# A change to a kernel

A Trainium2 kernel in raw Bass. Each change is traced through the code before it is run; then its result is given, and at the end why.

## The inputs

From the reference program:

~~~python
D_MODEL = 1024
BATCH = 1
SEQ = 1024
DEPTH = 1
DEC_BATCH = 8
DEC_SEQ = 1
PAST_LEN = 1024
PAGE_SIZE = 128
CHUNK = 128
A_GROUPS = 8
A_GROUP_DIM = 64
A_WIDTH = A_GROUPS * A_GROUP_DIM
HEAD_DIM = 64
HEADS_PER_GROUP = 4
DILATION_GROUPS = ((128, 1), (512, 4), (2048, 16))
N_DGROUPS = len(DILATION_GROUPS)
B_QK_WIDTH = N_DGROUPS * HEADS_PER_GROUP * HEAD_DIM
B_OUT_WIDTH = HEADS_PER_GROUP * HEAD_DIM
ROPE_THETA = 10000.0
IN_SPLITS = (A_WIDTH, 2 * A_WIDTH, 2 * A_WIDTH + B_QK_WIDTH, 2 * A_WIDTH + 2 * B_QK_WIDTH,
             2 * A_WIDTH + 3 * B_QK_WIDTH, 2 * A_WIDTH + 3 * B_QK_WIDTH + D_MODEL)
IN_WIDTH = 2 * A_WIDTH + 3 * B_QK_WIDTH + 2 * D_MODEL
N_EXPERT_GROUPS = 4
EXPERTS_PER_GROUP = 8
N_EXPERTS = N_EXPERT_GROUPS * EXPERTS_PER_GROUP
TOP_K = 2
D_EXPERT = 512
MOE_BLOCK = 128
EPS = 1e-6
kernel_name = 'gated_gmlp_dilated_swa_hiermoe_step'
~~~

The reference program's inputs, by name, type and shape:

~~~text
x_prompt: float32 [1, 1024, 1024]
x_sample: float32 [8, 1, 1024]
cache_kv_g0: float32 [1, 8, 128, 2, 4, 64]
cache_kv_g1: float32 [1, 8, 512, 2, 4, 64]
cache_kv_g2: float32 [1, 8, 1024, 2, 4, 64]
norm1_g: float32 [1, 1024]
w_in: float32 [1, 1024, 5376]
b_in: float32 [1, 5376]
a_ln_g: float32 [1, 512]
a_ln_b: float32 [1, 512]
w_spatial: float32 [1, 8, 128, 128]
b_spatial: float32 [1, 8, 128]
w_a_proj: float32 [1, 512, 1024]
w_b_proj: float32 [1, 256, 1024]
w_o: float32 [1, 1024, 1024]
norm2_g: float32 [1, 1024]
w_group_router: float32 [1, 1024, 4]
b_group_router: float32 [1, 4]
w_expert_router: float32 [1, 1024, 32]
b_expert_router: float32 [1, 32]
w_gate: float32 [1, 32, 1024, 512]
w_up: float32 [1, 32, 1024, 512]
w_down: float32 [1, 32, 512, 1024]
final_norm_g: float32 [1024]
~~~

## The kernel

This version passes the check below. Parts that the changes do not touch are left out, as marked.

~~~python
from contextlib import ExitStack, contextmanager
import numpy as np
import concourse.bass as bass
from concourse import mybir
from concourse.alu_op_type import AluOpType as ALU
ACT = mybir.ActivationFunctionType
F32 = mybir.dt.float32
F32R = mybir.dt.float32r
I32 = mybir.dt.int32
X = mybir.AxisListType.X
P = 128
D = 1024
KD = D // P
# ... lines 14 to 31 left out
NE = 32
# ... lines 33 to 36 left out
NBMAX = NE + 2 * TOK // BLK
NONE = 1 << 12
assert NONE > 2 * TOK
CW = 256
# ... lines 41 to 102 left out
def build(nc, a, out):
    ctx = ExitStack()
    with ctx:
# ... lines 106 to 109 left out
        def sem_b(name):
            return ctx.enter_context(nc.semaphore(name))
# ... lines 112 to 123 left out
        class Region:
            def __init__(self, at, end=top):
                self.at, self.end = at, end
            def __call__(self, name, shape, dt=F32):
                size = int(np.prod(shape[1:])) * 4
                t = nc.alloc_sbuf_tensor_at(name, shape, dt, offset=self.at)
                self.at += (size + 31) // 32 * 32
                assert self.at <= self.end, (name, self.at, self.end)
# ... lines 132 to 143 left out
        hh_at = keep.at
# ... lines 145 to 147 left out
        raw_at = r0.at
# ... lines 149 to 151 left out
        r1_at = r0.at
        psum = ctx.enter_context(nc.psum_tensor("psum", [P, 8, 512], F32))
        def bank(i):
            return psum[:, i, :]
        def chain_of(eng, s):
            n = [0]
            def link(ins):
                n[0] += 1
                ins.then_inc(s, 1)
                eng.wait_ge(s, n[0])
# ... lines 162 to 172 left out
        u_at = r1.at
        uT = r1("u_T", [P, 4, TOK])
        r1b_at = r1.at
# ... lines 176 to 254 left out
        def wait_evicted(eng, i):
            if i in DPOS:
                eng.wait_ge(s_z, DPOS[i] + 1)
            else:
                eng.wait_ge(s_fm, i - len(EVICT_DVE) + 1)
# ... lines 260 to 263 left out
        with nc.Block() as block:
# ... lines 265 to 377 left out
            def _(act):
                def h_hi(t):
                    r = rows(t)
                    act.wait_ge(s_hT, t + 1)
                    for half in range(2):
                        src = bank(3 + 2 * (t % 2) + half).rearrange("p (k q) -> p k q", k=4)[:, :, 0:r]
                        nc.scalar.copy(hh[:, 4 * half:4 * half + 4, t * P:t * P + r], src).then_inc(s_hh, 1)
# ... lines 385 to 398 left out
                nc.scalar.copy(bcol[:], bank(0)[:, 0:ZW // P]).then_inc(s_bcol, 1)
                def split_hi(c):
                    act.wait_ge(s_w[c % 2], 16 * (c // 2 + 1))
                    if c >= 2:
                        act.wait_ge(s_pj, FIRST_STEP[c - 1])
                    nc.scalar.activation(wh[:, c % 2].rearrange("p k n -> p (k n)"),
                                         raw[:, c % 2].rearrange("p k n -> p (k n)"),
                                         ACT.Copy).then_inc(s_wh, 1)
                norm_root(1)
                h_hi(0)
                split_hi(0)
                h_hi(1)
                for i in range(NSTEP + 3):
# ... lines 412 to 414 left out
                    if i < NSTEP and i == SPLIT_AT[STEPS[i][0]]:
                        split_hi(STEPS[i][0] + 1)
# ... lines 417 to 424 left out
                    if i >= 2 and i - 2 in TPOS:
# ... lines 426 to 430 left out
                        nc.scalar.copy(place_cols(dst[:], g, t),
                                       by_residue(bank(2)[:, 0:2 * P].rearrange("p (a q) -> p a q", a=2), g)) \
                            .then_inc(s_qk, 1)
                    if i >= 1 and i - 1 in AT_STEP:
                        b = AT_STEP[i - 1]
                        act.wait_ge(s_pT, b + 1)
                        nc.scalar.copy(probT[:, 0:H, :].rearrange("p a q -> p (a q)"), bank(5)).then_inc(s_pTa, 1)
# ... lines 438 to 453 left out
            def _(dve):
# ... lines 455 to 458 left out
                def split_lo(c):
                    dve.wait_ge(s_wh, c + 1)
                    nc.vector.tensor_tensor(wl[:, c % 2].rearrange("p k n -> p (k n)"),
                                            raw[:, c % 2].rearrange("p k n -> p (k n)"),
                                            wh[:, c % 2].rearrange("p k n -> p (k n)").bitcast(F32),
                                            ALU.subtract).then_inc(s_wl, 1)
                def h_lo(t):
                    r = rows(t)
                    for half in range(2):
                        dve.wait_ge(s_hh, 2 * t + half + 1)
                        src = bank(3 + 2 * (t % 2) + half).rearrange("p (k q) -> p k q", k=4)[:, :, 0:r]
                        cols = slice(t * P, t * P + r)
                        ks = slice(4 * half, 4 * half + 4)
                        nc.vector.tensor_tensor(hl[:, ks, cols], src, hh[:, ks, cols].bitcast(F32),
                                                ALU.subtract).then_inc(s_hl, 1)
# ... lines 474 to 484 left out
                split_lo(0)
                h_lo(1)
                for i in range(NSTEP + 3):
                    if i + 2 < TILES:
                        norm_rows(i + 2)
                    if i < NSTEP and i == SPLIT_AT[STEPS[i][0]]:
                        split_lo(STEPS[i][0] + 1)
# ... lines 492 to 669 left out
        assert r2c.at <= r3b.at
        glo_at = r3b.at
        glo = r3b("gate_logits_out", [P, 2, TOK])
        cmb_at = r3b.at
# ... lines 674 to 679 left out
        assert rm.at <= r3b.at
# ... lines 681 to 685 left out
        qb = Region(r3b.at)("sample_q_rows", [P, NS, HW])
# ... lines 687 to 695 left out
        assert r3.at >= r1_at + 2 * TOK * 4
# ... lines 697 to 774 left out
        def split_lo_chunk(dve, u):
            c = NC1 + u
            dve.wait_ge(s_wh, c + 1)
            nc.vector.tensor_tensor(wl[:, c % 2].rearrange("p k n -> p (k n)"),
                                    raw[:, c % 2].rearrange("p k n -> p (k n)"),
                                    wh[:, c % 2].rearrange("p k n -> p (k n)").bitcast(F32),
                                    ALU.subtract).then_inc(s_wl, 1)
# ... lines 782 to 799 left out
        def gate_logits(act, steps):
            for s in steps:
# ... lines 802 to 805 left out
                nc.scalar.copy(glo[:, f % 2, j * TC:(j + 1) * TC], gate_bank(s)).then_inc(s_gl, 1)
# ... lines 807 to 811 left out
        def load_unit(sp, u):
            cols = slice((u // 2) * CW, (u // 2 + 1) * CW)
            w = wa_v if u % 2 == 0 else wb_v
            sp.dma_start(abr[:, 0:proj_k(u)], w[:, :, cols]).then_inc(s_ab, 16)
        def unit_hi(act, u):
# ... lines 817 to 819 left out
            nc.scalar.copy(abh[:, u % 2, 0:proj_k(u)], abr[:, 0:proj_k(u)]).then_inc(s_abh, 1)
        def unit_lo(dve, u):
            dve.wait_ge(s_abh, u + 1)
            nc.vector.tensor_tensor(abl[:, u % 2, 0:proj_k(u)], abr[:, 0:proj_k(u)],
                                    abh[:, u % 2, 0:proj_k(u)].bitcast(F32), ALU.subtract).then_inc(s_abl, 1)
# ... lines 825 to 828 left out
        with nc.Block() as block:
# ... lines 830 to 924 left out
            def _(act):
# ... lines 926 to 933 left out
                def copy_o(t):
                    r = rows(t)
                    cols = slice(t * P, t * P + r)
                    act.wait_ge(s_oT, t + 1)
                    nc.scalar.copy(oh_[:, :, cols], bank(6)[:, 0:2 * r].rearrange("p (a q) -> p a q", a=2)) \
                        .then_inc(s_oh, 1)
                for t in range(TILES):
# ... lines 941 to 943 left out
                    if t < NG:
# ... lines 945 to 957 left out
                        for half in range(2):
                            m = nc.scalar.copy(us[:, 4 * half:4 * half + 4, :].rearrange("p b c -> p (b c)"),
# ... lines 960 to 971 left out
                for half in range(2):
                    nc.scalar.copy(sah[:, 2 * half:2 * half + 2, :], uT[:, 2 * half:2 * half + 2, :]).then_inc(s_sah, 1)
                    gate_logits(act, LAST[1 + half:2 + half])
                gate_logits(act, LAST[3:])
                def wo_hi(c):
                    act.wait_ge(s_wo[c % 2], 16 * (c // 2 + 1))
                    nc.scalar.copy(woh[:, c], raw[:, c % 2]).then_inc(s_woh, 1)
# ... lines 979 to 988 left out
            def _(dve):
# ... lines 990 to 994 left out
                for t in range(TILES):
                    r = rows(t)
                    nc.vector.tensor_scalar(va[0:r, t, :], va[0:r, t, :], mv[0:r, t, 0:1], mv[0:r, t, 1:2],
                                            ALU.subtract, ALU.mult).then_inc(s_nv, 1)
# ... lines 999 to 1006 left out
                for t in range(TILES):
                    r = rows(t)
                    cols = slice(t * P, t * P + r)
                    sa4 = uT[:, :, cols]
# ... lines 1011 to 1052 left out
                def combine(t):
# ... lines 1054 to 1077 left out
                    nc.vector.tensor_tensor(nrm[0:r, 0:n], lo.unsqueeze(1).to_broadcast([r, n, H]), nm,
                                            ALU.subtract).then_inc(s_cdf, 1)
# ... lines 1080 to 1104 left out
                for t in range(TILES + 1):
# ... lines 1106 to 1117 left out
                    if t:
                        r = rows(t - 1)
                        cols = slice((t - 1) * P, (t - 1) * P + r)
                        dve.wait_ge(s_oh, t)
                        nc.vector.tensor_tensor(ol_[:, :, cols], bank(6)[:, 0:2 * r].rearrange("p (a q) -> p a q", a=2),
                                                oh_[:, :, cols].bitcast(F32), ALU.subtract).then_inc(s_ol, 1)
                unit_lo(dve, 0)
                for half in range(2):
                    dve.wait_ge(s_sah, half + 1)
                    ms = slice(2 * half, 2 * half + 2)
                    nc.vector.tensor_tensor(sal[:, ms], uT[:, ms], sah[:, ms].bitcast(F32),
                                            ALU.subtract).then_inc(s_sal, 1)
                def wo_lo(c):
                    dve.wait_ge(s_woh, c + 1)
                    nc.vector.tensor_tensor(wol[:, c], raw[:, c % 2], woh[:, c].bitcast(F32),
                                            ALU.subtract).then_inc(s_wol, 1)
# ... lines 1134 to 1153 left out
            def _(pe):
# ... lines 1155 to 1211 left out
                for s, (u, n, j) in enumerate(GS):
# ... lines 1213 to 1220 left out
                    xh, xl = (sah, sal) if u % 2 == 0 else (oh_, ol_)
                    for k in range(proj_k(u)):
                        for i, (w_, x_) in enumerate(((abh, xh), (abh, xl), (abl, xh))):
# ... lines 1224 to 1241 left out
        UN = 6
        rc_at = (top - 3328) // 64 * 64
        wraw_at = rc_at - UN * 2048 * 4
        wraw = nc.alloc_sbuf_tensor_at("expert_raw", [P, UN, 2048], F32, offset=wraw_at)
        assert r5.at <= wraw_at
# ... lines 1247 to 1249 left out
        ramp = rc("ramps", [P, 4 + NE + 2 * NBMAX + 1 + P])
# ... lines 1251 to 1257 left out
        cmpo = rc("owner_compare", [NE, NBMAX])
        btf = rc("block_table_float", [1, 2, NBMAX])
        R4, R32, RB, R128 = 0, 4, 4 + NE, 4 + NE + NBMAX
# ... lines 1261 to 1263 left out
        oh = rw("chosen_onehots", [P, 2, TILES, NE])
        msk = rw("chosen", [P, TILES, NE])
        msum = rw("chosen_so_far", [P, TILES, NE])
# ... lines 1267 to 1269 left out
        em = rw("expert_logits", [P, NE])
        wmt = rw("weighted_match", [P, NE])
        wm1 = rw("match_max", [P, 1])
        trk = rw("rank_terms", [P, 2, NE])
# ... lines 1274 to 1277 left out
        cm32 = rw("total_compare", [NE, TILES])
        nbc = rw("expert_blocks", [NE, 1])
        nbb = rw("expert_blocks_wide", [NE, P])
        bsum = rw("block_number", [P, 2, TILES])
        rh = Region(r1_at + 4 * 8192, r1_at + 5 * 8192)
        tfb = rh("first_block_terms", [P, TILES, NE])
        ohb = rh("block_onehot", [P, 2, TILES, NBMAX])
        s_fc = sem_b("routing_consts_in")
        s_ui = [sem_b(f"expert_half_in{u}") for u in range(UN)]
        SLOT = [2, 3, 4, 5, 0, 1]
# ... lines 1288 to 1290 left out
        def load_half(sp, u, e):
            src = (gate_v, up_v, down_v)[u // 2]
            sp.dma_start(wraw[:, SLOT[u]].rearrange("p (k n) -> p k n", k=(2 if u >= 4 else 4)),
                         src[bass.ds(e, 1), u % 2].rearrange("o p k n -> (o p) k n")).then_inc(s_ui[u], 16)
# ... lines 1295 to 1323 left out
        weh = ra("expert_hi", [P, UN, 2048], F32R)
        rows_at = ra.at
        xTh = ra("block_T_hi", [P, KD, P], F32R)
        xTl = ra("block_T_lo", [P, KD, P], F32R)
        sil = ra("silu_gate", [P, DE])
        hid = ra("hidden", [P, DE])
        hTh = ra("hidden_T_hi", [P, 4, P], F32R)
        hTl = ra("hidden_T_lo", [P, 4, P], F32R)
        wel = Region(raw_at, r1_at)("expert_lo", [P, UN, 2048], F32R)
# ... lines 1333 to 1339 left out
        NPRE = 6
        ORDER = [NT] + list(range(NT))
        BY_PE = [1, 3, 5]
        BY_DVE = [t for t in ORDER if t not in BY_PE]
        s_c6 = sem_b("vector_chain_routing")
        s_ge = sem_b("group_diff_ready")
        s_gx = sem_b("group_exp_ready")
        s_vd = sem_b("value_diff_ready")
        s_vx = sem_b("value_exp_ready")
        r8x = Region(r7.at, wraw_at)
        xf = r8x("x_rows_final", [P, NPRE, D])
        gfr = r8x("final_norm_row", [P, D])
        r8 = Region(hh_at, r1_at)
        y1 = r8("first_rows", [P, TILES, D])
        y2 = r8("second_rows", [P, TILES, D])
        jk8 = r8("square_junk3", [P, D])
        dg = r8("gate_diagonals", [P, len(BY_PE), 2, P])
        xl = Region(wraw_at + 2 * 2048 * 4)("x_rows_final_rest", [P, TILES - NPRE, D])
        y_rows = [out[0][0, t * P:(t + 1) * P] for t in range(NT)] + [out[1].rearrange("b s d -> (b s) d")]
        def x_row(t):
            return xf[0:rows(t), t, :] if t < NPRE else xl[0:rows(t), t - NPRE, :]
        def summed(t):
            r = rows(t)
            if t in BY_PE:
                n = BY_PE.index(t) % 2
                return psum[0:r, 2 * n:2 * n + 2, :].rearrange("p b c -> p (b c)")
            return y1[0:r, t, :]
        s_dg = sem_b("gate_diagonals_ready")
        s_f1 = sem_b("first_added")
        s_f2 = sem_b("second_added")
        s_fp = sem_b("tile_summed_in_psum")
        s_ms8 = sem_b("squares3_summed")
        s_sq8 = sem_b("root3_ready")
        s_r8 = sem_b("scale3_ready")
        s_fo = sem_b("y_ready")
        s_out = sem_b("y_stored")
        s_gf = sem_b("final_gain_in")
        s_fi = [sem_b(f"expert_rows_in{t}") for t in range(TILES)]
        s_fx = [sem_b(f"x_rows_in_final{t}") for t in range(TILES)]
        s_bt = sem_b("block_table_ready")
# ... lines 1380 to 1385 stand in the diff
        s_xg = sem_b("block_rows_in")
        s_xT = sem_b("block_transposed")
        s_xh = sem_b("block_T_hi_ready")
        s_xl = sem_b("block_T_lo_ready")
        s_si = sem_b("silu_ready")
        s_hd = sem_b("hidden_ready")
        s_hT7 = sem_b("hidden_transposed")
        s_th = sem_b("hidden_T_hi_ready")
        s_tl = sem_b("hidden_T_lo_ready")
        s_xz = sem_b("block_rows_cleared")
        s_y = sem_b("block_out_ready")
        s_yo = sem_b("block_out_stored")
        def expert_of(eng, b):
            if isinstance(b, int) and b == 0:
                return 0
            return eng.value_load(blk[0:1, 0, bass.ds(b, 1)], min_val=0, max_val=NE - 1)
        @contextmanager
        def if_fresh(eng, b):
            if isinstance(b, int) and b == 0:
                yield
            else:
                with eng.If(eng.value_load(blk[0:1, 1, bass.ds(b, 1)], min_val=0, max_val=1) > 0):
                    yield
        def over_blocks(eng, body):
            body(0, 0, 0)
            eng.wait_ge(s_bt, 1)
            n = eng.value_load(nblk[0:1, 0:1], min_val=NE, max_val=NBMAX)
# ... lines 1413 to 1421 stand in the diff
        with nc.Block() as block:
            @block.sync
            def _(sp):
                def load_tile(t):
                    r = rows(t)
                    if t >= 2:
                        sp.wait_ge(s_x2, 2 * (t - 1))
                    sp.dma_start(xo[0:r, t % 2, :], x_rows[t]).then_inc(s_xi[t % 2], 16)
                load_tile(0)
                load_tile(1)
                sp.dma_start(g2row[:], a["norm2_g"][0].partition_broadcast(P)).then_inc(s_rc, 16)
                with nc.allow_non_contiguous_dma(reason="one column per feature tile"):
                    sp.dma_start(g2col[:], a["norm2_g"][0].rearrange("(k p) -> p k", p=P)).then_inc(s_rc, 16)
                sp.dma_start(wr[:, :, 0:4], a["w_group_router"][0].rearrange("(k p) n -> p k n", p=P)).then_inc(s_rc, 16)
                sp.dma_start(wr[:, :, 4:36], a["w_expert_router"][0].rearrange("(k p) n -> p k n", p=P)) \
                    .then_inc(s_rc, 16)
                sp.dma_start(brr[:, 0:4], a["b_group_router"][0].partition_broadcast(P)).then_inc(s_rc, 16)
                sp.dma_start(brr[:, 4:36], a["b_expert_router"][0].partition_broadcast(P)).then_inc(s_rc, 16)
                sp.dma_start(cbef[:], a["c_before"]).then_inc(s_fc, 16)
                sp.dma_start(cone[:], a["c_ones"]).then_inc(s_fc, 16)
                sp.dma_start(ramp[:], a["c_ramp"].partition_broadcast(P)).then_inc(s_fc, 16)
                sp.dma_start(valid[:], a["c_valid"]).then_inc(s_fc, 16)
                sp.dma_start(num[:], a["c_number"].rearrange("p c k t -> p c (k t)")).then_inc(s_fc, 16)
                for t in range(TILES):
                    r = rows(t)
                    if t + 2 < TILES:
                        load_tile(t + 2)
                    if t < 4:
                        load_half(sp, t, 0)
                    sp.wait_ge(s_x2, 2 * (t + 1))
                    sp.dma_start(x2_d[t * P:t * P + r], x2[0:r, t % 2, :]).then_inc(s_x2o[t % 2], 16)
                    sp.wait_ge(s_h2, t + 1)
                    sp.dma_start(h2_d[t * P:t * P + r], h2[0:r, t % 2, :]).then_inc(s_h2o[t % 2], 16)
                for i in range(2):
                    sp.wait_ge(s_x2o[i], 16 * len(range(i, TILES, 2)))
                    sp.wait_ge(s_h2o[i], 16 * len(range(i, TILES, 2)))
                def load(e, halves):
                    for u in halves:
                        sp.wait_ge(s_ul[u // 2], 2 * e - 1 + u % 2)
                        load_half(sp, u, e)
# ... lines 1462 to 1466 left out
                with sp.Fori(3, NE) as e:
                    load(e, range(4))
                    load(e - 1, range(4, UN))
                load(NE - 1, range(4, UN))
                sp.wait_ge(s_bt, 1)
                sp.dma_start(gfr[:], a["final_norm_g"].partition_broadcast(P)).then_inc(s_gf, 16)
                for t in range(TILES):
                    if t == NPRE:
                        sp.wait_ge(s_ul[0], 2 * NE)
                    sp.dma_start(x_row(t), x2_d[t * P:t * P + rows(t)]).then_inc(s_fx[t], 16)
                last2 = sp.value_load(nblk[0:1, 1:2], min_val=NE - 2, max_val=NBMAX - 2)
                sp.wait_ge(s_yo, 16 * last2 + 32)
# ... lines 1479 to 1487 left out
            def _(pool):
# ... lines 1489 to 1496 left out
                def gather(b, buf):
                    if later(b, 2):
                        pool.wait_ge(s_xT, b - 1)
                    if later(b, 1):
                        pool.wait_ge(s_xg, 16 * b)
                    if later(b, 2):
# ... lines 1503 to 1506 left out
                    pool.indirect_dma_start(xg[:, buf], None, h2_d[:, :],
                                            bass.IndirectOffsetOnAxis(ap=idx[:] if later(b, 2) else tab[:, b:b + 1],
                                                                      axis=0),
                                            bounds_check=TOK - 1, oob_is_err=False).then_inc(s_xg, 16)
                def scatter(b):
                    if later(b, 1):
# ... lines 1513 to 1519 left out
                    pool.wait_ge(s_y, count)
# ... lines 1521 to 1523 left out
                def body(b, even, odd):
                    gather(b + 1, 1 - odd)
                    if later(b, 2):
                        scatter(b - 2)
                gather(0, 0)
                last2 = over_blocks(pool, body)
                scatter(last2)
                scatter(last2 + 1)
                pool.wait_ge(s_xg, 16 * last2 + 48)
                pool.wait_ge(s_yo, 16 * last2 + 32)
            @block.scalar
            def _(act):
                def tile_hi(t):
# ... lines 1537 to 1539 left out
                    nc.scalar.copy(mth[:, t % 2, :, 0:r], mrg[:, :, token_cols(t)]).then_inc(s_mth, 1)
# ... lines 1541 to 1548 left out
                def copy_T(t):
# ... lines 1550 to 1553 left out
                    for half in range(2):
                        nc.scalar.copy(h2T[:, t % 2, 4 * half:4 * half + 4, 0:r],
# ... lines 1556 to 1568 left out
                def split_hi(m, b):
                    with if_fresh(act, b):
                        e = expert_of(act, b)
                        for u in (2 * m, 2 * m + 1):
                            act.wait_ge(s_ui[u], 16 * e + 16)
                            if later(b, 1):
                                act.wait_ge(s_um[m], 2 * b - 1 + u % 2)
                            nc.scalar.copy(weh[:, u], wraw[:, SLOT[u]]).then_inc(s_uh[m], 1)
                split_hi(0, 0)
                split_hi(1, 0)
                act.wait_ge(s_ge, 1)
                nc.scalar.activation(ge[:], ge[:], ACT.Exp).then_inc(s_gx, 1)
                act.wait_ge(s_vd, 1)
                nc.scalar.activation(v12[:, 1], v12[:, 1], ACT.Exp).then_inc(s_vx, 1)
                def silu(b):
                    act.wait_ge(s_um[0], 2 * b + 2)
                    if later(b, 1):
                        act.wait_ge(s_hd, b)
                    nc.scalar.activation(sil[:], bank(0), ACT.Silu).then_inc(s_si, 1)
                def rows_hi(b):
                    act.wait_ge(s_xT, b + 1)
                    for half in range(2):
                        nc.scalar.copy(xTh[:, 4 * half:4 * half + 4].rearrange("p k q -> p (k q)"),
                                       bank(2 + half)).then_inc(s_xh, 1)
                def hidden_hi(b):
                    act.wait_ge(s_hT7, b + 1)
                    nc.scalar.copy(hTh[:].rearrange("p k q -> p (k q)"), bank(4)).then_inc(s_th, 1)
                def out_rows(b):
                    act.wait_ge(s_um[2], 2 * b + 2)
                    if later(b, 1):
                        act.wait_ge(s_yo, 16 * b)
                    for half in range(2):
                        nc.scalar.copy(yb[:, 512 * half:512 * half + 512], bank(5 + half)).then_inc(s_y, 1)
                def body(b, even, odd):
                    if later(b, 1):
                        split_hi(0, b)
                        silu(b - 1)
                    rows_hi(b)
                    if later(b, 1):
                        split_hi(1, b)
                    if later(b, 2):
                        out_rows(b - 2)
                    if later(b, 1):
                        hidden_hi(b - 1)
# ... lines 1613 to 1621 stand in the diff
                        nc.scalar.mul(dg[:, n, c, :], ident[:], gate2[:, t, c:c + 1]).then_inc(s_dg, 1)
                for i, t in enumerate(ORDER):
                    r = rows(t)
                    if t in BY_PE:
                        act.wait_ge(s_fp, BY_PE.index(t) + 1)
                    else:
                        act.wait_ge(s_f2, BY_DVE.index(t) + 1)
                    if i:
                        act.wait_ge(s_ms8, i)
                    nc.scalar.activation(jk8[0:r, :], summed(t), ACT.Square,
                                         accum_out=ss[0:r, t:t + 1]).then_inc(s_ms8, 1)
                    act.wait_ge(s_ms8, i + 1)
                    nc.scalar.activation(ss[0:r, t:t + 1], ss[0:r, t:t + 1], ACT.Sqrt, scale=1.0 / D,
                                         bias=eps[0:r, :]).then_inc(s_sq8, 1)
            @block.vector
            def _(dve):
                link = chain_of(dve, s_c5)
                def tile_lo(t):
                    r = rows(t)
                    dve.wait_ge(s_mth, t + 1)
                    nc.vector.tensor_tensor(mtl[:, t % 2, :, 0:r], mrg[:, :, token_cols(t)],
                                            mth[:, t % 2, :, 0:r].bitcast(F32), ALU.subtract).then_inc(s_mtl, 1)
                def add_rows(t):
                    r = rows(t)
                    dve.wait_ge(s_wop, t + 1)
                    dve.wait_ge(s_xi[t % 2], 16 * (t // 2 + 1))
                    if t >= 2:
                        dve.wait_ge(s_x2o[t % 2], 16 * (t // 2))
                        dve.wait_ge(s_h2T, t - 1)
                    for half in range(2):
                        cols = slice(512 * half, 512 * half + 512)
                        nc.vector.tensor_tensor(x2[0:r, t % 2, cols], bank(2 * (t % 2) + half)[0:r, :],
                                                xo[0:r, t % 2, cols], ALU.add).then_inc(s_x2, 1)
                def inverse_root(t):
                    r = rows(t)
                    dve.wait_ge(s_sq5, 2 * t + 2)
                    link(nc.vector.reciprocal(rstd[0:r, t:t + 1], ss[0:r, t:t + 1]))
                def normed(t):
                    r = rows(t)
                    if t >= 2:
# ... lines 1662 to 1665 left out
                def choose(t):
# ... lines 1667 to 1676 left out
                    link(V.tensor_scalar(pen[0:r, :], w4[0:r, :], wm1[0:r, :], 1.0, ALU.is_equal, ALU.subtract))
# ... lines 1678 to 1680 left out
                    for c in range(2):
                        v = v12[0:r, c, t:t + 1]
                        link(V.tensor_reduce(v, em[0:r, :], X, ALU.max))
                        link(V.scalar_tensor_tensor(wmt[0:r, :], em[0:r, :], v, ramp[0:r, R32:R32 + NE],
# ... lines 1685 to 1697 left out
                def place(t):
                    r = rows(t)
                    dve.wait_ge(s_rn, t + 1)
                    V.tensor_tensor(trk[0:r], oh[0:r, :, t, :],
                                    rank_bank(t)[0:r, 0:NE].unsqueeze(1).to_broadcast([r, 2, NE]),
# ... lines 1703 to 1742 left out
                link(V.tensor_tensor(cm32[:], ramp[0:NE, R128:R128 + TILES],
                                     bank(0)[0:NE, 0:1].to_broadcast([NE, TILES]), ALU.is_lt))
                link(V.tensor_reduce(nbc[:], cm32[:], X, ALU.add))
                V.tensor_scalar(nbb[:], nbc[:].to_broadcast([NE, P]), 1.0, None, ALU.max).then_inc(s_nb, 1)
# ... lines 1747 to 1749 left out
                for c in range(2):
                    link(V.tensor_tensor(tfb[:], oh[:, c],
                                         bank(1)[:, 0:NE].unsqueeze(1).to_broadcast([P, TILES, NE]), ALU.mult))
                    link(V.tensor_reduce(bsum[:, c], tfb[:], X, ALU.add))
                    link(V.scalar_tensor_tensor(bsum[:, c], cnt[:, c], 1.0, bsum[:, c], ALU.subtract, ALU.add))
# ... lines 1755 to 1757 left out
                V.tensor_tensor(cmpo[:], ramp[0:NE, RB:RB + NBMAX], bank(1)[0:NE, 64:65].to_broadcast([NE, NBMAX]),
                                ALU.is_ge).then_inc(s_cmo, 1)
                link = chain_of(dve, s_c6)
                def split_lo(m, b):
                    with if_fresh(dve, b):
                        e = expert_of(dve, b)
                        for u in (2 * m, 2 * m + 1):
                            dve.wait_ge(s_uh[m], 2 * e + 1 + u % 2)
                            nc.vector.tensor_tensor(wel[:, u], wraw[:, SLOT[u]], weh[:, u].bitcast(F32),
                                                    ALU.subtract).then_inc(s_ul[m], 1)
                def hidden(b):
                    dve.wait_ge(s_si, b + 1)
                    dve.wait_ge(s_um[1], 2 * b + 2)
                    if later(b, 1):
                        dve.wait_ge(s_hT7, b)
                    nc.vector.tensor_tensor(hid[:], bank(1), sil[:], ALU.mult).then_inc(s_hd, 1)
                def rows_lo(b):
                    for half in range(2):
                        dve.wait_ge(s_xh, 2 * b + half + 1)
                        nc.vector.tensor_tensor(
                            xTl[:, 4 * half:4 * half + 4].rearrange("p k q -> p (k q)"), bank(2 + half),
                            xTh[:, 4 * half:4 * half + 4].rearrange("p k q -> p (k q)").bitcast(F32),
                            ALU.subtract).then_inc(s_xl, 1)
                def hidden_lo(b):
                    dve.wait_ge(s_th, b + 1)
                    nc.vector.tensor_tensor(hTl[:].rearrange("p k q -> p (k q)"), bank(4),
                                            hTh[:].rearrange("p k q -> p (k q)").bitcast(F32),
                                            ALU.subtract).then_inc(s_tl, 1)
                def block_table():
                    owner, fresh = btf[:, 0, :], btf[:, 1, :]
                    dve.wait_ge(s_own, 1)
                    link(V.tensor_scalar(owner, bank(7)[0:1, 0:NBMAX], float(NE - 1), None, ALU.min))
                    link(V.memset(fresh[:, 0:1], 1.0))
                    link(V.tensor_tensor(fresh[:, 1:], owner[:, 1:], owner[:, 0:NBMAX - 1], ALU.not_equal))
                    link(V.tensor_copy(nblk[:, 0:1], bank(7)[0:1, 64:65]))
                    link(V.tensor_scalar(nblk[:, 1:2], bank(7)[0:1, 64:65], -2.0, None, ALU.add))
                    V.tensor_copy(blk[:], btf[:]).then_inc(s_bt, 1)
                def gates():
                    dve.wait_ge(s_gx, 1)
                    link(V.tensor_reduce(pg[:], ge[:], X, ALU.add))
                    link(V.reciprocal(pg[:], pg[:]))
                    dve.wait_ge(s_vx, 1)
                    link(V.tensor_scalar(wmx[:], v12[:, 1], 1.0, None, ALU.add))
                    link(V.reciprocal(wmx[:], wmx[:]))
                    link(V.tensor_tensor(gate2[:, :, 0], pg[:], wmx[:], ALU.mult))
                    link(V.tensor_tensor(gate2[:, :, 1], gate2[:, :, 0], v12[:, 1], ALU.mult))
                dve.wait_ge(s_tm, 1)
                prod = bank(4)[:, 0:NBMAX]
                link(V.tensor_scalar(tbf[:], prod, float(TOK - NONE), -float(TOK), ALU.is_ge, ALU.mult))
                V.scalar_tensor_tensor(tab[:, 0:NBMAX], prod, float(NONE), tbf[:], ALU.add, ALU.add).then_inc(s_tb, 1)
                link(V.tensor_scalar(tab[:, NBMAX:2 * NBMAX], prod, float(NONE), None, ALU.add))
                V.tensor_tensor(ge[:], logits[:, :, 0:4], gmx[:].unsqueeze(2).to_broadcast([P, TILES, 4]),
                                ALU.subtract).then_inc(s_ge, 1)
                V.tensor_tensor(v12[:, 1], v12[:, 1], v12[:, 0], ALU.subtract).then_inc(s_vd, 1)
                def body(b, even, odd):
                    split_lo(0, b)
                    if later(b, 1):
                        hidden(b - 1)
                    rows_lo(b)
                    split_lo(1, b)
                    if later(b, 1):
                        hidden_lo(b - 1)
                        split_lo(2, b - 1)
                    else:
# ... lines 1822 to 1830 stand in the diff
                        t = ORDER[i]
                        r, n = rows(t), BY_DVE.index(t)
                        dve.wait_ge(s_fx[t], 16)
                        dve.wait_ge(s_fi[t], 32)
                        nc.vector.scalar_tensor_tensor(y1[0:r, t, :], y1[0:r, t, :], gate2[0:r, t, 0:1],
                                                       x_row(t), ALU.mult, ALU.add).then_inc(s_f1, 1)
                        dve.wait_ge(s_f1, n + 1)
                        nc.vector.scalar_tensor_tensor(y1[0:r, t, :], y2[0:r, t, :], gate2[0:r, t, 1:2],
                                                       y1[0:r, t, :], ALU.mult, ALU.add).then_inc(s_f2, 1)
                    if i:
                        t = ORDER[i - 1]
                        r = rows(t)
                        dve.wait_ge(s_sq8, i)
                        nc.vector.reciprocal(rstd[0:r, t:t + 1], ss[0:r, t:t + 1]).then_inc(s_r8, 1)
                        dve.wait_ge(s_r8, i)
                        nc.vector.scalar_tensor_tensor(y2[0:r, t, :], summed(t), rstd[0:r, t:t + 1],
                                                       gfr[0:r, :], ALU.mult, ALU.mult).then_inc(s_fo, 1)
            @block.tensor
            def _(pe):
                def products(t, half, ks):
                    r = rows(t)
                    for k in ks:
                        for i, (x_, w_) in enumerate(((mth, woh), (mth, wol), (mtl, woh))):
                            m = nc.tensor.matmul(bank(2 * (t % 2) + half)[0:r, :], x_[:, t % 2, k, 0:r],
                                                 w_[:, 2 * half:2 * half + 2, k, :], start=(k == 0 and i == 0),
                                                 stop=(k == KD - 1 and i == 2))
                    return m
                def rows_turned(t):
                    r = rows(t)
                    pe.wait_ge(s_x2, 2 * (t + 1))
                    if t:
                        pe.wait_ge(s_h2c, 2 * t)
                    for k in range(KD):
                        m = nc.tensor.transpose(bank(4 + k // 4)[:, (k % 4) * P:(k % 4) * P + r],
                                                x2[0:r, t % 2, k * P:(k + 1) * P], ident[0:r, 0:r])
                    m.then_inc(s_h2T, 1)
                def router(t):
                    r = rows(t)
                    pe.wait_ge(s_h2c, 2 * t + 2)
                    if t == 0:
# ... lines 1871 to 1877 left out
                def ranks(t):
                    dst = rank_bank(t)[:, 0:NE]
# ... lines 1880 to 1906 left out
                nc.tensor.matmul(bank(0)[0:NE, 0:1], msum[:, NT, :], cone[:, 0:1], start=True, stop=True) \
                    .then_inc(s_tot, 1)
                pe.wait_ge(s_nb, 1)
                strict, incl = cbef[0:NE, 0:NE], ident[0:NE, 0:NE]
                nc.tensor.matmul(bank(1)[:, 0:NE], nbb[:], strict, start=True, stop=True)
                nc.tensor.matmul(bank(1)[0:NE, 64:65], strict, nbb[:, 0:1], start=True, stop=False)
                nc.tensor.matmul(bank(1)[0:NE, 64:65], incl, nbb[:, 0:1], start=False, stop=True)
                nc.tensor.matmul(bank(7)[0:1, 64:65], nbb[:, 0:1], cone[0:NE, 0:1], start=True, stop=True) \
                    .then_inc(s_fe, 1)
                for c in range(2):
                    pe.wait_ge(s_ow, c + 1)
                    for t in range(TILES):
                        m = nc.tensor.matmul(bank(4)[:, 0:NBMAX], ohp[:, c, t, :], ohb[:, c, t, :],
                                             start=(c == 0 and t == 0), stop=(c == 1 and t == TILES - 1))
                m.then_inc(s_tm, 1)
                pe.wait_ge(s_cmo, 1)
                nc.tensor.matmul(bank(7)[0:1, 0:NBMAX], cone[0:NE, 0:1], cmpo[:], start=True, stop=True) \
                    .then_inc(s_own, 1)
                def rows_T(b, buf):
                    pe.wait_ge(s_xg, 16 * b + 16)
                    if later(b, 1):
                        pe.wait_ge(s_xl, 2 * b)
                    for k in range(KD):
                        m = nc.tensor.transpose(bank(2 + k // 4)[:, (k % 4) * P:(k % 4 + 1) * P],
                                                xg[:, buf, k * P:(k + 1) * P], ident[:])
                    m.then_inc(s_xT, 1)
                def gate_up(m_, b):
                    e = expert_of(pe, b)
                    if later(b, 1):
                        pe.wait_ge((s_si, s_hd)[m_], b)
                    for u in range(2):
                        pe.wait_ge(s_ul[m_], 2 * e + 1 + u)
                        if m_ == 0:
                            pe.wait_ge(s_xl, 2 * b + 1 + u)
                        for k in range(4):
                            cols = slice(512 * k, 512 * k + 512)
                            h_, l_ = weh[:, 2 * m_ + u, cols], wel[:, 2 * m_ + u, cols]
                            xh, xl = xTh[:, 4 * u + k], xTl[:, 4 * u + k]
                            for i, (x_, w_) in enumerate(((xh, h_), (xh, l_), (xl, h_))):
                                m = nc.tensor.matmul(bank(m_), x_, w_, start=(u == 0 and k == 0 and i == 0),
                                                     stop=(u == 1 and k == 3 and i == 2))
                        m.then_inc(s_um[m_], 1)
                def hidden_T(b):
                    pe.wait_ge(s_hd, b + 1)
                    if later(b, 1):
                        pe.wait_ge(s_tl, b)
# ... lines 1953 to 1969 stand in the diff
                                                         start=(u == 0 and k == 0 and i == 0),
                                                         stop=(u == 1 and k == 1 and i == 2))
                        m.then_inc(s_um[2], 1)
                def body(b, even, odd):
                    rows_T(b, odd)
                    if later(b, 2):
                        down(b - 2)
                    if later(b, 1):
                        hidden_T(b - 1)
# ... lines 1979 to 1987 stand in the diff
                    pe.wait_ge(s_fi[t], 32)
                    if n >= 2:
                        pe.wait_ge(s_fo, ORDER.index(BY_PE[n - 2]) + 1)
                    for half in range(2):
                        cols = slice(512 * half, 512 * half + 512)
                        dst = bank(2 * (n % 2) + half)
                        nc.tensor.matmul(dst, ident[:], x_row(t)[:, cols], start=True, stop=False)
                        nc.tensor.matmul(dst, dg[:, n, 0, :], y1[:, t, cols], start=False, stop=False)
                        m = nc.tensor.matmul(dst, dg[:, n, 1, :], y2[:, t, cols], start=False, stop=True)
                    m.then_inc(s_fp, 1)
_INS = ["x_prompt", "x_sample", "cache_kv_g0", "cache_kv_g1", "cache_kv_g2", "norm1_g", "w_in", "b_in",
        "a_ln_g", "a_ln_b", "w_spatial", "b_spatial", "w_a_proj", "w_b_proj", "w_o", "norm2_g",
        "w_group_router", "b_group_router", "w_expert_router", "b_expert_router", "w_gate", "w_up",
        "w_down", "final_norm_g"]
_OUTS = [(1, SEQ, D), (NS, 1, D)] + [(1, 1, KEEP[g], 2, H, DH) for g in range(NG)] + \
        [(1, NS, 1, 2, H, DH)] * NG + [(1, NS, 1, AW)]
def _constants():
    f = np.float32
    c = {"c_ident": np.eye(P, dtype=f)}
    q, k = np.arange(P)[:, None], np.arange(P)[None, :]
    band = np.concatenate([k >= q, k <= q], axis=1)
    c["c_mask"] = np.where(band, f(0), f(NEG)).astype(f)
    c["c_mask2"] = np.where(((q - k) % 2 == 0) & (k <= q), f(0), f(NEG)).astype(f)
    inv = (f(1.0) / (f(10000.0) ** (np.arange(DH // 2, dtype=f) * f(2.0 / DH)))).astype(f)
    table = np.zeros((NG, TILES, P, 2 * DH), f)
    tokens = np.arange(SEQ)
    for g, d in enumerate((1, 4, NT)):
        order = tokens.reshape(SEQ // d, d).T.reshape(-1)
        pos = np.concatenate([order, np.full(P, PAST)]).astype(f)
        ang = (pos[:, None] * inv[None]).astype(f).astype(np.float64)
        cos, sin = np.cos(ang).astype(f), np.sin(ang).astype(f)
        table[g] = np.concatenate([cos, cos, -sin, sin], axis=1).reshape(TILES, P, 2 * DH)
    c["c_rope"] = table
    c["c_before"] = (q < k).astype(f)
    c["c_ones"] = np.ones((P, P), f)
    c["c_causal_T"] = (q <= k).astype(f)
    c["c_ramp"] = np.concatenate([NEG_GROUPS - np.arange(NEG_GROUPS), NE - np.arange(NE),
                                  np.arange(NBMAX), BLK * np.arange(NBMAX + 1), np.arange(P) - P]).astype(f)
    token = np.arange(TILES)[None] * P + np.arange(P)[:, None]
# ... lines 2027 to 2043 left out
~~~

## The check

Each version is built for the chip and then run in the instruction-level simulator with its race detector on. The run must end, and the outputs must be finite and agree with the reference within bounds. A version can fail by a data race, a semaphore race, a deadlock, NaN or inf, wrong values, a read of memory that it has not written, or a refusal by the build. The simulator fills memory that was never written with NaN and refuses most reads of bytes that still belong to an earlier tile. The race detector takes semaphore waits and drains, with what follows from them, as order. Queue order serves between TensorE's matmuls and transposes, except in the row-tile case below; on another engine it does not order a compute instruction's write after an earlier compute instruction's read, whatever the distance. It also counts as data races, when nothing orders them, two engines on one PSUM bank and 32-partition quadrant, reads included; two matmuls from different row tiles of one tiling mode into one bank and quadrant; and two Pool instructions in which different Q7 cores both read or both write the same 16 partitions, the cores being counted from each operand's start partition. A wait on an engine's compute instruction covers its earlier compute instructions. Most reads of SBUF or PSUM bytes last written under another tensor's name are refused, padding included.

## Change 1, to the kernel above

~~~diff
--- before.py
+++ after.py
@@ -1380,6 +1380,8 @@
         s_uh = [sem_b(f"{n}_hi_ready") for n in ("gate", "up", "down")]
         s_ul = [sem_b(f"{n}_lo_ready") for n in ("gate", "up", "down")]
         s_um = [sem_b(f"{n}_multiplied") for n in ("gate", "up", "down")]
+        s_lh = sem_b("last_down_hi_ready")
+        s_ll = sem_b("last_down_lo_ready")
         s_tb = sem_b("slot_table_ready")
         s_ix = sem_b("block_tokens_copied")
         s_ox = sem_b("block_out_rows_copied")
@@ -1413,9 +1415,10 @@
             last2 = eng.value_load(nblk[0:1, 1:2], min_val=NE - 2, max_val=NBMAX - 2)
             body(1, 0, 1)
             with eng.Fori(2, NBMAX - 1, 2) as b:
-                for odd in range(2):
-                    with eng.If(b + odd < n):
-                        body(b + odd, b, odd)
+                with eng.If(b < n):
+                    body(b, b, 0)
+                    with eng.If(b + 1 < n):
+                        body(b + 1, b, 1)
             return last2
         def later(b, d):
             return not isinstance(b, int) or b >= d
@@ -1613,9 +1616,11 @@
                         split_hi(2, b - 1)
                 last2 = over_blocks(act, body)
                 silu(last2 + 1)
+                for u in range(2):
+                    act.wait_ge(s_ui[4 + u], 16 * NE)
+                    nc.scalar.copy(weh[:, u], wraw[:, SLOT[4 + u]]).then_inc(s_lh, 1)
+                hidden_hi(last2 + 1)
                 out_rows(last2)
-                hidden_hi(last2 + 1)
-                split_hi(2, last2 + 1)
                 out_rows(last2 + 1)
                 for n, t in enumerate(BY_PE):
                     for c in range(2):
@@ -1822,9 +1827,14 @@
                         block_table()
                         gates()
                 last2 = over_blocks(dve, body)
+                def last_lo(u):
+                    dve.wait_ge(s_lh, u + 1)
+                    nc.vector.tensor_tensor(wel[:, u], wraw[:, SLOT[4 + u]], weh[:, u].bitcast(F32),
+                                            ALU.subtract).then_inc(s_ll, 1)
+                last_lo(0)
                 hidden(last2 + 1)
+                last_lo(1)
                 hidden_lo(last2 + 1)
-                split_lo(2, last2 + 1)
                 dve.wait_ge(s_gf, 16)
                 for i in range(TILES + 1):
                     if i < TILES and ORDER[i] not in BY_PE:
@@ -1953,17 +1963,23 @@
                     for k in range(4):
                         m = nc.tensor.transpose(bank(4)[:, k * P:(k + 1) * P], hid[:, k * P:(k + 1) * P], ident[:])
                     m.then_inc(s_hT7, 1)
-                def down(b):
-                    e = expert_of(pe, b)
-                    pe.wait_ge(s_tl, b + 1)
-                    if later(b, 1):
-                        pe.wait_ge(s_y, 2 * b)
-                    for u in range(2):
-                        pe.wait_ge(s_ul[2], 2 * e + 1 + u)
+                def down(b, halves=range(2), last=False):
+                    if not last:
+                        e = expert_of(pe, b)
+                    if 0 in halves:
+                        pe.wait_ge(s_tl, b + 1)
+                        if later(b, 1):
+                            pe.wait_ge(s_y, 2 * b)
+                    for u in halves:
+                        if last:
+                            pe.wait_ge(s_ll, u + 1)
+                        else:
+                            pe.wait_ge(s_ul[2], 2 * e + 1 + u)
+                        at = u if last else 4 + u
                         for k in range(2):
                             for half in range(2):
                                 cols = slice(1024 * k + 512 * half, 1024 * k + 512 * half + 512)
-                                h_, l_ = weh[:, 4 + u, cols], wel[:, 4 + u, cols]
+                                h_, l_ = weh[:, at, cols], wel[:, at, cols]
                                 xh, xl = hTh[:, 2 * u + k], hTl[:, 2 * u + k]
                                 for i, (x_, w_) in enumerate(((xh, h_), (xh, l_), (xl, h_))):
                                     m = nc.tensor.matmul(bank(5 + half), x_, w_,
@@ -1979,9 +1995,10 @@
                     gate_up(0, b)
                     gate_up(1, b)
                 last2 = over_blocks(pe, body)
-                down(last2)
+                down(last2, [0])
                 hidden_T(last2 + 1)
-                down(last2 + 1)
+                down(last2, [1])
+                down(last2 + 1, last=True)
                 pe.wait_ge(s_dg, 2 * len(BY_PE))
                 for n, t in enumerate(BY_PE):
                     pe.wait_ge(s_fx[t], 16)
~~~

### Trace

1. The diff in order.
 - Semaphores: `s_lh` and `s_ll` are added.
 - `over_blocks`: two sibling `If`s become an outer `If(b < n)` that holds `If(b + 1 < n)`; indices b and b+1.
 - ACT tail: after `silu(last2 + 1)`, the copies of `wraw[:, SLOT[4 + u]]` go into `weh[:, u]`. `hidden_hi(last2 + 1)` moves ahead of `out_rows(last2)`, and `split_hi(2, last2 + 1)` goes. Touches `weh` slots 0 and 1, `hTh`, bank 4, `s_ui[4..5]`, `s_lh`.
 - DVE tail: `last_lo(0)` and `last_lo(1)` surround `hidden`, and `split_lo(2, last2 + 1)` goes. Touches `wel` slots 0 and 1, `s_ll`.
 - `down`: it gains `halves` and `last`, with the slot index `at`.
 - PE tail: `down(last2, [0])`, `hidden_T(last2 + 1)`, `down(last2, [1])`, `down(last2 + 1, last=True)`. Touches banks 4, 5, 6 and reads of `hTh` and `hTl`.

2. Loop control. `Fori(2, NBMAX - 1, 2)` gives b = 2, 4, and so on. For n = 32, b = 30 runs bodies 30 and 31, and b = 32 skips both. For n = 33, b = 32 runs body 32, and the inner test 33 < 33 fails. Since b + 1 < n implies b < n, the set and order of bodies are unchanged on every engine. `if_fresh` adds one more nesting level; nothing printed limits it.

3. Does the last block always belong to expert 31, as `s_ui[4 + u], 16 * NE` assumes? `V.tensor_scalar(nbb[:], nbc..., 1.0, None, ALU.max)` gives every expert at least one block, and the blocks follow expert order, so block n-1 is owned by expert 31. Its down halves are the last loads into raw slots `SLOT[4] = 0` and `SLOT[5] = 1`.
 If expert 31 has two blocks, the loop also splits it into `weh[:, 4:6]`; the tail repeats the split elsewhere from the same raw bytes. The values agree.

4. Are those raw bytes loaded, and do they stay? `load(NE - 1, range(4, UN))` waits for `s_ul[2]` at 61 and 62. Those come from expert 30's split, whose block is at most n-2 and so is handled by `split_lo(2, b - 1)` inside a body. Removing the tail split therefore starves no printed wait.
 The late tiles `xl` start at `wraw_at + 2 * 2048 * 4`, above raw slots 0 and 1, so they leave the down halves alone.

5. May ACT overwrite `weh[:, 0:2]`? Its last readers are `gate_up(0, n-1)` on PE and `split_lo(0, ...)` on DVE. `silu(last2 + 1)` waits `s_um[0]` at 2(n-1)+2 = 2n, which covers all gate matmuls. Those waited on `s_ul[0]` up to 64, which covers the DVE reads.
 `last_lo(u)` writes `wel[:, u]` after `s_lh`, downstream of the same wait. `gate_up(1, n-1)` uses slots 2 and 3. The new operands are SBUF on both engines, with shapes [P, 2048], and both are written under the tensor names that PE reads. This place is ordered.

6. Counts on `s_um[2]` and `s_y`. With n = 32, `down(30, [0])` waits `s_tl` >= 31 and `s_y` >= 60, then raises `s_um[2]` to 61. `down(30, [1])` raises it to 62, which meets `out_rows(30)`. `down(31, last=True)` waits `s_tl` >= 32, `s_y` >= 62, and `s_ll` 1 and 2, and raises `s_um[2]` to 64. The two-part accumulation in banks 5 and 6 keeps one start and one stop; the transposes between its parts go to bank 4, so no `start` clears bits in banks 5 or 6.

7. Could the tail deadlock? ACT reaches `hidden_hi(31)` needing `s_hT7` >= 32 from `hidden_T(31)`. That needs `s_hd` 32 from DVE `hidden(31)`, which needs `s_si` 32, already issued by ACT, and `s_um[1]` 64. `last_lo(0)` before it needs `s_lh` 1, also issued earlier. `down(30, [0])`, ahead of `hidden_T(31)` on PE, needs `s_y` 60 from `out_rows(29)`, which sits in body 31. Every wait has an earlier source, so the tail runs on.

8. Now the split of `down(last2)` around `hidden_T`. The matmuls read `hTh[:, 2 * u + k], hTl[:, 2 * u + k]`. For u = 1 these are columns 2 and 3, holding block 30's hidden activations. Is there a second buffer for block 31? `hTh = ra("hidden_T_hi", [P, 4, P], F32R)` and its `hTl` twin have none, and `hidden_hi` writes all of `hTh[:]`.
 With n = 32, the PE order is: `down(30, [0])` reads `hTh[0:2]`; `hidden_T(31)` does `m.then_inc(s_hT7, 1)`, giving 32; `down(30, [1])` reads `hTh[2:4]`.
 ACT `hidden_hi(31)` does `act.wait_ge(s_hT7, b + 1)`, which is 32, then writes `hTh[0:4]`. That increment is on an instruction issued before the half-1 matmuls, so a wait on it covers `down(30, [0])` only.

9. Is there any other ACT wait that covers half 1? ACT's earlier tail waits are `s_um[0]` 64 and `s_hd` 31 in `silu(31)` and `s_ui` at 512 for the raw halves; none of them follows `down(30, [1])`. The wait that would cover it, `act.wait_ge(s_um[2], 2 * b + 2)` in `out_rows(last2)`, now stands after `hidden_hi`. In the old order both `out_rows(30)` on ACT and the whole `down(30)` before `hidden_T(31)` on PE gave the order.
 In the loop, `down(b - 2)` still precedes `hidden_T(b - 1)` whole, so only the tail is exposed.

10. The same for `hTl`: `hidden_lo(31)` waits `s_th` 32, which comes from `hidden_hi(31)`. DVE's earlier tail waits, `s_si` 32, `s_um[1]` 64, `s_hT7` 31 and `s_lh` 2, do not cover half 1 either. So DVE writes `hTl[2:4]` unordered with PE's reads for block 30: a second race of the same kind.

11. Bank 4 itself: `hidden_T(31)` waits `s_tl` 31, after both readers of block 30's transposes. It is sound.

12. Weighing. The unordered pair is PE's read of `hTh[:, 2:4]` in `down(last2, [1])` against ACT's write in `hidden_hi(last2 + 1)`, for every n. Wrong values for block n-2 are possible if ACT overtakes PE, but depend on timing; the missing order does not. The race detector should report `hTh` first, with `hTl` behind it. The forecast is a data race.

Verdict before the run: it fails with a data race (chance of passing: 3 in 100).

### Result

The version failed with a data race.

~~~text
RaceCondition: Single-core race (core 0)
WRITE(hidden_T_hi_8870) without proper synchronization with prior op READ(hidden_T_hi_8870) which is PE instruction #8527, but this WRITE is only synchronized with PE instructions through #8522.
Prior Instruction I-12297 :  PE Matmult out=[dt.float32@psum_set+3072:[[4096, 128], [1, 512]]] in=[dt.float32r@expert_lo_8872_set+10752:[[12288, 128], [1, 512]], dt.float32r@hidden_T_hi_8870_set+256:[[512, 128], [1, 128]]] start_tensor_calc=False stop_tensor_calc=False tile_size=(128, 128) tile_position=(0, 0) 
Current Instruction I-9826 : ACT TensorCopy wait:S[hidden_transposed]>=R[Activation_tmp_9823] out=[dt.float32r@hidden_T_hi_8870_set:[[512, 128], [1, 512]]] in=[dt.float32@psum_set+2048:[[4096, 128], [1, 512]]]  update:S[hidden_T_hi_ready]++1
~~~

## Trying a fix

Steps 8 to 10 found it: the ACT write is `hidden_hi(last2 + 1)`, waiting on `hidden_transposed`. PE #8527 reads `hTh` at +256, column 2, in `down(last2, [1])`; ACT's order reaches only PE #8522. One `s_um[2]` wait before the write also orders `hTl`.

~~~diff
--- before.py
+++ after.py
@@ -1620,4 +1620,5 @@
                     act.wait_ge(s_ui[4 + u], 16 * NE)
                     nc.scalar.copy(weh[:, u], wraw[:, SLOT[4 + u]]).then_inc(s_lh, 1)
+                act.wait_ge(s_um[2], 2 * last2 + 2)
                 hidden_hi(last2 + 1)
                 out_rows(last2)
~~~

Count 2 * last2 + 2 arrives with the last matmul of `down(last2, [1])`, so ACT's `hTh` write follows every read; `hidden_lo` waits on `s_th` and inherits that order. No cycle appears: that half needs neither `hidden_hi(last2 + 1)` nor `out_rows(last2)`. The later increments follow `s_tl`, hence this wait. The PE split and the early copy both stay. What remains is a fault in left-out lines that the first one hid; a pass is likely. Chance of passing: 92 in 100.

The patched version passed the check.

The run confirms that the patched version passes every part of the check, though it was not run on a chip. The patch cures the fault on both `hTh` and `hTl`. It gives up the overlap of block n-1's two splits with `down(last2, [1])`; `hidden_T(last2 + 1)` may still go first on PE. Putting `out_rows(last2)` back ahead of `hidden_hi(last2 + 1)` would give the same order, but undo that line.

## Why change 1 failed

The deciding rule is the check's: a wait on an engine's compute instruction covers its earlier compute instructions, not later ones. In the kernel before the change, the whole of `down(last2)` preceded `hidden_T(last2 + 1)` on PE, and `out_rows(last2)` preceded `hidden_hi(last2 + 1)` on ACT; either order protected `hTh`.

A chip could give wrong values: the Trainium skill's architecture page says engines run in parallel unless semaphores order them, so block n-2's down weights could be multiplied with block n-1's activations.

The trace in hindsight. The forecast was right. Steps 8 and 9 decided it, and they hold; the first result settles the `hTh` pair. The counts of step 6 hold on recount: `s_um[2]` 61, 62, 64; `s_y` 60 and 62.

Step 10's second race, on `hTl`, is not named by the message. The code bears it out, and the patched version orders it through `s_th`. Its pass agrees with steps 2 to 7, whose loop, reuse of slots 0 and 1 and raw-half loads it keeps.

To carry over. When a consumer is split around a producer whose semaphore releases an overwrite of the consumer's single-buffered operand, check that the half now issued after the increment is covered by some other wait of the writer.
